# A change to a kernel

A Trainium2 kernel in raw Bass. Each change is traced through the code before it is run; then its result is given, and at the end why.

## The inputs

From the reference program:

~~~python
D_MODEL = 1024
BATCH = 1
SEQ = 1024
DEPTH = 1
DEC_BATCH = 1
DEC_SEQ = 32
PAST_LEN = 1024
CHUNK = 64
N_HEADS = 16
N_KV_HEADS = 4
HEAD_DIM = 64
GROUP = N_HEADS // N_KV_HEADS
WINDOW = 128
N_BACK_CHUNKS = WINDOW // CHUNK
D_ATTN = N_HEADS * HEAD_DIM
D_KV = N_KV_HEADS * HEAD_DIM
D_LRU = D_MODEL
N_LRU_BLOCKS = 16
LRU_BLOCK = D_LRU // N_LRU_BLOCKS
LRU_C = 8.0
LRU_CONV_W = 4
D_FF = 3 * D_MODEL
FFN_CONV_W = 3
N_BRANCH = 2
D_IN = 2 * D_LRU + D_ATTN + 2 * D_KV + N_BRANCH * D_MODEL
IN_SPLITS = [D_LRU, 2 * D_LRU, 2 * D_LRU + D_ATTN, 2 * D_LRU + D_ATTN + D_KV, 2 * D_LRU + D_ATTN + 2 * D_KV]
EPS = 1e-6
NEG = -1e30
kernel_name = "hawk_swa_sink_convffn_stream"
~~~

The reference program's inputs, by name, type and shape:

~~~text
x_prompt: float32 [1, 1024, 1024]
x_sample: float32 [1, 32, 1024]
state_lru_conv: float32 [1, 1, 3, 1024]
state_lru_h: float32 [1, 1, 1024]
cache_k: float32 [1, 1, 128, 4, 64]
cache_v: float32 [1, 1, 128, 4, 64]
state_ffn_conv: float32 [1, 1, 2, 3072]
g_mix: float32 [1, 1024]
w_in: float32 [1, 1024, 5632]
b_gate: float32 [1, 2048]
w_lru_conv: float32 [1, 4, 1024]
b_lru_conv: float32 [1, 1024]
w_lru_a: float32 [1, 16, 64, 64]
b_lru_a: float32 [1, 1024]
w_lru_i: float32 [1, 16, 64, 64]
b_lru_i: float32 [1, 1024]
lru_lambda: float32 [1, 1024]
g_q: float32 [1, 64]
g_k: float32 [1, 64]
attn_sink: float32 [1, 16]
w_br_lru: float32 [1, 1024, 1024]
w_br_attn: float32 [1, 1024, 1024]
w_out: float32 [1, 1024, 1024]
g_ffn: float32 [1, 1024]
w_up: float32 [1, 1024, 6144]
w_ffn_conv: float32 [1, 3, 3072]
b_ffn_conv: float32 [1, 3072]
w_down: float32 [1, 3072, 1024]
~~~

## The kernel

This version passes the check below. Parts that the changes do not touch are left out, as marked.

~~~python
from contextlib import ExitStack
import concourse.bass as bass
import numpy as np
from concourse import mybir
F32 = mybir.dt.float32
F32R = mybir.dt.float32r
ACT = mybir.ActivationFunctionType
ALU = mybir.AluOpType
AXX = mybir.AxisListType.X
P = 128
DM, SEQ, DSEQ, PAD = 1024, 1024, 32, 4
NKV, HD, CHUNK, WIN = 4, 64, 64, 128
DFF = 3 * DM
KT = DM // P
# ... lines 15 to 17 left out
CHUNKS = [(0, 354), (354, 354), (708, 352)]
# ... lines 19 to 24 left out
PAIR_B = PAIR_G + KT // 2
PAIR_R = PAIR_B + KT // 2
PAIR_G0 = PAIR_R + KT
PAIR_O = PAIR_G0 + KT
PAIR_F = PAIR_O + KT // 2
FFN_PARTS = FT // KT
PAIRS_PER_PART = KT + KT // 2
NPAIR = PAIR_F + FFN_PARTS * PAIRS_PER_PART
NSLOT = 2 * NPAIR
def out_before(p):
    return 3 * (p if p <= PAIR_V else p - 1)
X_ACT = dict(R=out_before(PAIR_B))
# ... lines 37 to 43 left out
Y_DVE = dict(B=3, G0=3 + 3 * KT // 2)
Y_DVE["O"] = Y_DVE["G0"] + 3
Y_DVE["F"] = Y_DVE["O"] + 3 * KT // 2
START = 4
NORM_BLOCKS = [(n, min(P * b, cn - P)) for n, (_, cn) in enumerate(CHUNKS) for b in range(3)]
UP, DOWN = 3 * KT, 3 * KT // 2
X_END = X_DVE["F"] + FFN_PARTS * DOWN
Y_END = Y_DVE["F"] + FFN_PARTS * (UP + DOWN)
VEC = {}
# ... lines 53 to 59 left out
class Count:
    def __init__(self, sem):
        self.sem, self.n, self.turns = sem, 0, []
# ... lines 63 to 67 left out
        for i, k, _ in self.turns:
# ... lines 69 to 72 left out
    def leave(self, trips):
        _, k, start = self.turns.pop()
        assert self.n - start == k, (self.n - start, k)
        self.n = start + k * trips
def build(nc, xT, W, wab, vecs, mats, kc, vc, yT, o_lconv, o_h, o_fconv, o_kp, o_ks, o_vp, o_vs):
    ctx = ExitStack()
    with ctx:
        def sem(name):
            return ctx.enter_context(nc.semaphore(name))
# ... lines 82 to 92 left out
        FULL = [P, KT, T]
        x_hi, _ = place("x_hi", FULL, F32R)
        x_lo, _ = place("x_lo", FULL, F32R)
# ... lines 96 to 98 left out
        resid = sb("resid", FULL, F32, at_c)
        sqsum = sb("sqsum", FULL, F32, at_d)
        merged = sb("merged", FULL, F32, at_e)
# ... lines 102 to 107 left out
        k_sq = [resid[:, 4, :], resid[:, 5, :]]
        kG = [merged[:, 4, :], merged[:, 7, :]]
        pt = sb("pt", [P, 2, 4 * P], F32, at_e + 6 * T * 4)
        kout = sb("kout", [P, 2, WIN + DSEQ], F32, at_e + (5 * T * 4 + 31) // 32 * 32)
        w_raw, w_hi, w_lo = [], [], []
# ... lines 113 to 119 left out
        ident, ones, bones = mat[:, 0, :], mat[:, 1, :], mat[:, 2, :]
# ... lines 121 to 140 left out
        def ta(name, shape):
            size = 4 * int(np.prod(shape[1:]))
            t = sb(name, shape, F32, at[0])
            at[0] += (size + 31) // 32 * 32
            assert at[0] <= end
            return t
        vtok = ta("vtok", [P, SEQ // P + 1, 2 * P])
        prA = ta("prA", [P, 4, 2 * P])
        prB = ta("prB", [P, 4, 2 * P])
        prS = ta("prS", [P, 2, 2 * P])
        kcs = ta("kcs", [P, 2, WIN])
        vcs = ta("vcs", [P, 2 * P])
        rq = ta("rq", [P, 2, 2, 2 * NC + 2])
        nrq = ta("nrq", [P, 2, 2, 2 * NC + 2])
        small = [ta(f"small{i}", [P, 6, 4]) for i in range(2)]
        at = [tr]
        GB = ta("GB", [P, FFN_HIST + T])
        GC = [ta(f"GC{i}", [P, 354]) for i in range(3)]
        GV = [ta(f"GV{i}", [P, 354]) for i in range(3)]
        at = [tr]
# ... lines 161 to 167 stand in the diff
        def V(name, i=0, n=1):
            a, _ = VEC[name]
            return vec[:, a + i:a + i + n]
        def VD(name, i, n=1):
            a, _ = VEC[name]
            return vec[:, bass.ds(i + a, n)]
        def row(t, k, c0, cn):
            if isinstance(k, int):
                return t[:, k, c0:c0 + cn]
            return t[:, bass.ds(k, 1), c0:c0 + cn].rearrange("p a n -> p (a n)")
        def cols(c0, n):
            return slice(c0, c0 + n) if isinstance(c0, int) else bass.ds(c0, n)
        s_vec = sem("tables_loaded")
        s_x = [sem(f"x_loaded{i}") for i in range(2 * len(CHUNKS))]
        s_cache = sem("cache_loaded")
        s_xres = [sem(f"residual_x_loaded{k}") for k in range(2)]
        s_wab = sem("lru_gate_weights_loaded")
        wx_loaded, wy_loaded = sem("wx_loaded"), sem("wy_loaded")
        wx_ready, wy_ready = sem("wx_ready"), sem("wy_ready")
        w_hi_done = sem("w_hi_done")
        x_done, y_done = sem("x_done"), sem("y_done")
        x_act, y_act = sem("x_freed_by_act"), sem("y_freed_by_act")
        x_dve, y_dve = sem("x_freed_by_dve"), sem("y_freed_by_dve")
        act_c, dve_c = sem("act_chain"), sem("dve_chain")
# ... lines 192 to 198 stand in the diff
        a_kc, a_qs, a_qrt, a_S, a_stat, a_exp, a_nrm, a_T, a_ev, a_O, a_hi, a_lo = (
            sem(f"att_{x}") for x in ("cached_k_scaled", "q_sums", "q_roots", "scores", "stats", "exp", "normalised", "transposed",
                                      "p_copied", "out", "hi", "lo"))
        r_fix, r_x0, r_xc, r_ps, r_tanh, r_sqa, r_om, r_root, r_h, r_z, r_hi, r_lo = (
            sem(f"lru_{x}") for x in ("history", "x0", "xc", "psum", "tanh", "a_squared", "one_minus_a2", "root", "h",
                                      "z", "hi", "lo"))
        m_mrg, m_hi, m_lo = sem("merged"), sem("merged_hi"), sem("merged_lo")
        f_fix, f_c0, f_conv, f_gelu, f_hi, f_lo = (
            sem(f"ffn_{x}") for x in ("history", "c0", "conv", "gelu", "hi", "lo"))
        s_out = sem("outputs_stored")
        s_own = [sem(f"own_{x}") for x in ("pool", "pe", "act")]
# ... lines 210 to 234 left out
        SUMS_BANK, SUMS_COL = (6, 3), (0, 2 * P)
# ... lines 236 to 257 left out
                work[-1][1].append(i % KT)
            return work
        def filled_in(g):
            return [c for c, ks in fill_of(g) if ks[-1] == KT - 1]
        LAST_CHUNKS = [chunk_of(PAIR_G, c) for c in range(3 * G_TILES + 1, 3 * KT)]
        @block.sync
        def _(sp):
            for n, (c0, cn) in enumerate(CHUNKS):
# ... lines 266 to 276 stand in the diff
                for s, (done, loaded) in enumerate(((x_done, wx_loaded), (y_done, wy_loaded))):
                    sp.wait_ge(done, i * 3 + 3)
                    sp.dma_start(w_raw[s][:, :], W[bass.ds(i * 2 + (2 + s), 1)].rearrange("a p n -> (a p) n")).then_inc(loaded, 16)
            sp.wait_ge(r_lo, START + 3 * KT)
            sp.dma_start(o_lconv, st_lconv[:, :, :, :]).then_inc(s_out, 16)
            sp.dma_start(o_h, st_h[:, :, :]).then_inc(s_out, 16)
            sp.wait_ge(f_lo, 3 * FT)
            sp.dma_start(o_fconv, st_fconv[:, :, :, :]).then_inc(s_out, 16)
            for k in range(KT):
                sp.wait_ge(x_dve if k % 2 == 0 else y_dve, (X_END if k % 2 == 0 else Y_END) - 3 * (KT // 2 - 1 - k // 2))
                sp.dma_start(yT[k], resid[:, k, :]).then_inc(s_out, 16)
            sp.wait_ge(s_out, 16 * (6 + 3 + KT))
        @block.gpsimd
        def _(pool):
            def split(p, slots=(0, 1)):
                for s in slots:
                    loaded, ready = ((wx_loaded, wx_ready), (wy_loaded, wy_ready))[s]
                    pool.wait_ge(loaded, p * 16 + 16)
                    if not isinstance(p, int):
                        pool.sem_inc(s_own[0], 1)
                    nc.gpsimd.tensor_scalar(w_hi[s][:, :], w_raw[s][:, :], 1.0, 0.0, ALU.mult, ALU.add).then_inc(w_hi_done, 1)
                    pool.wait_ge(w_hi_done, p * 2 + (s + 1))
# ... lines 299 to 319 stand in the diff
        def _(pe):
            def chunk(s, n, hi, lo, before=None, to=None, ks=range(KT)):
                cc, cn = CHUNKS[n]
                out = bank[3 * s + n if to is None else to]
                for k in ks:
                    if before is not None:
                        before(k)
                    for j, (w, x) in enumerate(((w_hi, hi), (w_hi, lo), (w_lo, hi))):
                        last = nc.tensor.matmul(out[:, 0:cn], w[s][:, k * P:(k + 1) * P], x[:, k, cc:cc + cn],
                                                start=(k == 0 and j == 0), stop=(k == KT - 1 and j == 2))
                if ks[-1] == KT - 1:
                    last.then_inc(x_done if s == 0 else y_done, 1)
            def tile(s, i, p0, hi, lo, free=None, freed=None, before=None, after=None):
                pe.wait_ge(wx_ready if s == 0 else wy_ready, i + (p0 + 1))
                for n, (c0, cn) in enumerate(CHUNKS):
                    if free is not None:
                        pe.wait_ge(free, freed + (n - 2))
                    chunk(s, n, hi, lo, None if before is None else lambda k: before(n, k))
                    if after is not None:
                        after(n)
            def loop_tiles(p0, trips, hix, lox, hiy, loy, fx, x0, fy, y0):
                with pe.Fori(0, trips) as i:
                    tile(0, i, p0, hix, lox, fx, i * 3 + x0)
                    tile(1, i, p0, hiy, loy, fy, i * 3 + y0)
            def last_row(sem_, value):
                def before(n, k):
                    if k == KT - 1:
# ... lines 347 to 353 stand in the diff
                last.then_inc(n_ps, 1)
            def norm_spread(which, n):
                pe.wait_ge(n_dg, 3 * which + n + 1)
# ... lines 357 to 379 stand in the diff
                pe.wait_ge((x_act, y_act)[a], c + 1)
                if m > 1:
                    pe.wait_ge(h_rt, m - 1)
                nc.tensor.matmul(bank[6 + m % 2][:, 0:cn], bones, k_sq[a][:, c0:c0 + cn], start=True, stop=True).then_inc(h_ps, 1)
            def key_sums(a):
                def before(n, k):
                    for c in ((0, 1) if (n, k) == (0, 0) else (2,) if (n, k) == (0, KT // 2) else ()):
                        key_sum(a, c)
                return before
            def v_half(tt, s):
                t0 = tt * P if tt < SEQ // P else T - P
                to = bank[tt % 6]
                for k in range(4 * s, 4 * s + 4):
                    for j, (w, x) in enumerate(((w_hi, x_hi), (w_hi, x_lo), (w_lo, x_hi))):
                        last = nc.tensor.matmul(to[:, 0:2 * P], x[:, k, t0:t0 + P], w[s][:, (k % 4) * 2 * P:(k % 4 + 1) * 2 * P],
                                                start=(k == 0 and j == 0), stop=(k == KT - 1 and j == 2))
                return last
            def query_sums(a, b):
                for u in range(units_of(b)):
# ... lines 399 to 401 left out
                    last = nc.tensor.matmul(bank[SUMS_BANK[a]][:, at:at + 2], sq, bones[:, 0:P:HD], start=True, stop=True)
                if b == NC:
                    last.then_inc(a_qs, 1)
            def scores(g):
# ... lines 406 to 412 left out
                lo = max(0, b - 2) * CHUNK
                for u in range(units_of(b)):
                    for e in range(2):
                        rows = slice(64 * e, 64 * e + 64)
                        q = queries(q_rows[a], e, b, u)
                        if b == NC:
                            nc.tensor.matmul(bank[4 + e][:, 0:DSEQ], q, kG[a][rows, SMP:T], start=True, stop=True)
                            last = nc.tensor.matmul(bank[4 + e][:, DSEQ:DSEQ + WIN], q, kcs[rows, a, :], start=True, stop=True)
                        else:
                            n = keys_of(b)[1]
                            last = nc.tensor.matmul(bank[4 + e][:, u * 192:u * 192 + n], q, kG[a][rows, lo:lo + n], start=True, stop=True)
                last.then_inc(a_S, 1)
            def transposes(g):
# ... lines 426 to 429 left out
                for i, (c0, kn, _) in enumerate(groups_of(b)):
                    for v in range(2 * units_of(b)):
                        last = nc.tensor.transpose(bank[6 + i][0:kn, v * P:v * P + P], pr_of(b)[:, v, c0:c0 + kn], ident)
                last.then_inc(a_T, 1)
            def product(g):
                a, b = block_of(g)
                groups = groups_of(b)
# ... lines 437 to 440 left out
                for e in range(2):
                    ch = slice(a * P + 64 * e, a * P + 64 * e + 64)
                    for i, (_, kn, m) in enumerate(groups):
                        v = vcs[0:kn, ch] if m is None else vtok[0:kn, m, ch]
                        last = nc.tensor.matmul(bank[3][64 * e:64 * e + 64, 0:n], v, pt[0:kn, i, e * n:e * n + n],
                                                start=(i == 0), stop=(i == len(groups) - 1))
                last.then_inc(a_O, 1)
            def beside(s, p, n, ks):
                if ks[0] == 0:
                    if n == 0:
                        pe.wait_ge(wx_ready if s == 0 else wy_ready, p + 1)
                    if s == 1:
                        pe.wait_ge(x_act, out_before(p) + n + 1)
                    elif p == PAIR_Q1:
                        pe.wait_ge(v_free, 7 + n)
                    else:
                        pe.wait_ge(y_act, out_before(p) + n - 2)
                chunk(s, n, x_hi, x_lo, to=n, ks=ks)
# ... lines 459 to 468 stand in the diff
            for tt in range(6):
                pe.wait_ge(*((x_act, out_before(2) + tt + 1) if tt < 3 else (y_act, out_before(2) + tt - 2)))
                v_half(tt, 0)
            pe.wait_ge(wy_ready, PAIR_V + 1)
            for tt in range(3):
                v_half(tt, 1).then_inc(v_done, 1)
            pe.wait_ge(h_rt, 6)
            for tt in range(6, 9):
# ... lines 477 to 493 left out
            for g in range(1, BLOCKS):
# ... lines 495 to 498 left out
                if g in SUMS_AT:
                    pe.wait_ge(x_act, out_before(PAIR_G))
                    pe.wait_ge(y_act, out_before(PAIR_G))
# ... lines 502 to 514 left out
            def gated(p0, stage, between=None, second=None, before=None):
# ... lines 516 to 521 left out
                if before is not None:
                    pe.wait_ge(r_lo, START + 3 * (KT - 1))
# ... lines 524 to 530 left out
            def lru_gates(j, n):
                cn = CHUNKS[n][1]
                pe.wait_ge(r_xc, j * 3 + (n + 1))
                pe.wait_ge(r_tanh, j * 3 + (START + n))
                nc.tensor.matmul(bank[6][:, 0:cn], wabs[:, 0, :], XC[n][:, 0:cn], start=True, stop=True)
                nc.tensor.matmul(bank[7][:, 0:cn], wabs[:, 1, :], XC[n][:, 0:cn], start=True, stop=True).then_inc(r_ps, 1)
# ... lines 537 to 549 left out
            gated(PAIR_G0, "G0", gates_first, gates_later, last_row(r_lo, START + 3 * (KT - 1)))
            pe.wait_ge(m_lo, KT - 1)
            tile(0, 0, PAIR_O, x_hi, x_lo, x_dve, X_DVE["O"], before=last_row(m_lo, KT - 1))
            tile(1, 0, PAIR_O, x_hi, x_lo, y_dve, Y_DVE["O"])
            loop_tiles(PAIR_O + 1, KT // 2 - 2, x_hi, x_lo, x_hi, x_lo, x_dve, X_DVE["O"] + 3, y_dve, Y_DVE["O"] + 3)
            last_o = 3 * (KT // 2 - 1)
            tile(0, 0, PAIR_F - 1, x_hi, x_lo, x_dve, X_DVE["O"] + last_o)
            def norm_begins(n, k):
                if (n, k) == (1, KT - 3):
                    norm_sums(1, 0)
                elif (n, k) == (2, 3):
                    norm_spread(1, 0)
# ... lines 562 to 570 stand in the diff
                pe.wait_ge(x_act, f * UP + (X_ACT["F"] + UP))
                pe.sem_inc(s_own[1], 1)
                with pe.Fori(0, KT // 2) as j:
                    pair = f * PAIRS_PER_PART + j
                    tile(0, pair, PAIR_F + KT, act_hi, act_lo, x_dve, f * DOWN + j * 3 + X_DVE["F"],
# ... lines 576 to 582 stand in the diff
            with pe.Fori(0, FFN_PARTS - 1) as i:
                f = i + 1
                pe.wait_ge(x_dve, f * DOWN + X_DVE["F"])
                pe.sem_inc(s_own[1], 1)
                with pe.Fori(0, KT) as j:
                    up(f, j)
                down(f)
        @block.scalar
        def _(act):
            A = nc.scalar.activation
            def wait(sem_, value):
                act.wait_ge(sem_, value)
                act.sem_inc(s_own[2], 1)
# ... lines 596 to 606 stand in the diff
                    kk = slice(h * KT // 2, (h + 1) * KT // 2)
                    act.wait_ge(s_x[2 * n + h], 16)
                    A(merged[:, kk, c0:c0 + cn], resid[:, kk, c0:c0 + cn], ACT.Square).then_inc(n_sq, 1)
            act.sem_inc(r_tanh, START)
            act.wait_ge(s_eps, 1)
            A(warm[:, :], epsc[:, 0:1], ACT.Sqrt)
# ... lines 613 to 625 stand in the diff
            def head_out(s, p, n, to, square, b):
                c0, cn = CHUNKS[n]
                act.wait_ge(x_done if s == 0 else y_done, 3 * p + n + 1)
                A(to[:, c0:c0 + cn], bank[b][:, 0:cn], ACT.Copy)
                A(square[:, c0:c0 + cn], bank[b][:, 0:cn], ACT.Square).then_inc(x_act if s == 0 else y_act, 1)
            def key_root(a, c):
                c0, cn = CHUNKS[c]
                m = 3 * a + c
                act.wait_ge(h_ps, m + 1)
                if m > 2:
                    act.wait_ge(h_rdy, m - 2)
                A(irms[:, c0:c0 + cn], bank[6 + m % 2][:, 0:cn], ACT.Sqrt, bias=epsc[:, 0:1], scale=1.0 / HD).then_inc(h_rt, 1)
            def v_out(tt):
                act.wait_ge(*((v_done, tt + 1) if tt < 6 else (y_done, 3 * PAIR_V + tt - 5)))
                A(vtok[:, tt, :], bank[tt % 6][:, 0:2 * P], ACT.Copy).then_inc(v_free, 1)
            def query_root(a):
                act.wait_ge(a_qs, a + 1)
                sums = bank[SUMS_BANK[a]][:, SUMS_COL[a]:SUMS_COL[a] + 4 * NC + 2].rearrange("p (u e) -> p e u", e=2)
                A(rq[:, a, :, 0:2 * NC + 1], sums, ACT.Sqrt, bias=epsc[:, 1:2]).then_inc(a_qrt, 1)
            def exps(g):
# ... lines 646 to 648 left out
                for v in range(nu):
                    e, u = (v // 2, v % 2) if nu == 4 else (v, 0)
                    A(pr_of(b)[:, v, at:at + keys], bank[4 + e][:, u * 192:u * 192 + keys], ACT.Exp,
                      bias=sm[:, 1, v:v + 1], scale=rq[:, a, e, 2 * b + u:2 * b + u + 1], accum_out=sm[:, 4, v:v + 1])
                act.wait_ge(a_sink, g + 1)
                A(sm[:, 3, 0:nu], sm[:, 2, 0:nu], ACT.Exp).then_inc(a_exp, 1)
            def att_hi(g):
                a, b = block_of(g)
                cn = DSEQ if b == NC else CHUNK
                act.wait_ge(a_O, g + 1)
                A(c_hi[:, 4 * a:4 * a + 4, columns(b)], bank[3][:, 0:4 * cn].rearrange("p (t r) -> p r t", r=4),
                  ACT.Copy).then_inc(a_hi, 1)
            def gate_out(s, p, n):
                c0, cn = CHUNKS[n]
                j = GATES[2 * (p - PAIR_G) + s]
# ... lines 664 to 672 stand in the diff
                for s in range(2):
                    for n in range(3):
                        r_ = 2 * (p - 1) + s
                        head_out(s, p, n, q_rows[0][:, :, r_], q_sq[0][:, :, r_], 3 * s + n)
            for tt in range(6):
                v_out(tt)
            query_root(0)
            act.wait_ge(h_rdy, 6)
# ... lines 681 to 768 left out
            with act.Fori(0, KT - 1) as j:
                wait(r_xc, j * 3 + 3)
                lru_u(j + 1)
                wait(r_lo, j * 3 + START)
# ... lines 773 to 780 left out
            act.wait_ge(r_lo, START + 3 * (KT - 1))
# ... lines 782 to 785 left out
            with act.Fori(0, KT - 1) as k:
                wait(m_mrg, k * 3 + 3)
                A(row(x_hi, k, 0, T), row(merged, k, 0, T), ACT.Copy, scale=0.5).then_inc(m_hi, 1)
            for n, (c0, cn) in enumerate(CHUNKS):
                act.wait_ge(m_mrg, 3 * (KT - 1) + n + 1)
                A(row(x_hi, KT - 1, c0, cn), row(merged, KT - 1, c0, cn), ACT.Copy, scale=0.5).then_inc(m_hi, 1)
# ... lines 792 to 796 left out
            def h_squares(i, s, n):
                (c0, cn), free, freed = CHUNKS[n], (x_dve, y_dve)[s], (X_DVE, Y_DVE)[s]["O"]
                wait(free, i * 3 + (freed + n + 1))
                A(row(merged, i * 2 + s, c0, cn), row(resid, i * 2 + s, c0, cn), ACT.Square).then_inc(n_sq, 1)
            with act.Fori(0, KT // 2 - 1) as i:
                for s in range(2):
                    for n in range(3):
                        h_squares(i, s, n)
            last = KT // 2 - 1
            for n in range(3):
                h_squares(last, 0, n)
# ... lines 808 to 822 stand in the diff
                    used = f * (UP + DOWN) + j * 3 + Y_DVE["F"]
                    ft = f * KT + j
                    for n, (c0, cn) in enumerate(CHUNKS):
                        act.wait_ge(x_done, p3 + (3 * PAIR_F + n + 1))
                        A(GB[:, FFN_HIST + c0:FFN_HIST + c0 + cn], bank[n][:, 0:cn], ACT.Copy).then_inc(x_act, 1)
                    wait(f_fix, ft + 1)
                    for n, (c0, cn) in enumerate(CHUNKS):
                        wait(y_dve, used + (n - 2))
                        A(GC[n][:, 0:cn], GB[:, FFN_HIST + c0:FFN_HIST + c0 + cn], ACT.Identity,
                          bias=VD("fconv_b", ft), scale=VD("fconv_w", ft * 3 + 2)).then_inc(f_c0, 1)
                    for n, (c0, cn) in enumerate(CHUNKS):
                        wait(f_conv, ft * 3 + (n + 1))
                        A(GC[n][:, 0:cn], GC[n][:, 0:cn], ACT.Gelu_apprx_tanh).then_inc(f_gelu, 1)
                    for n, (c0, cn) in enumerate(CHUNKS):
                        wait(y_dve, used + (n + 1))
                        A(row(act_hi, j, c0, cn), GV[n][:, 0:cn], ACT.Copy).then_inc(f_hi, 1)
        @block.vector
        def _(dve):
            D = nc.vector
            ch = Count(dve_c)
            def link(ins):
                ch.inc(ins)
                dve.wait_ge(dve_c, ch.value())
            def norm_scale(which, n):
                root, y, m, t = (nst[:, i, 6 * n:6 * n + 6] for i in range(4))
                dve.wait_ge(n_rt, 3 * which + n + 1)
                link(D.reciprocal(y, root))
                D.tensor_scalar(m, bank[n][:, 0:6], -0.5 / DM, -0.5 * EPS, ALU.mult, ALU.add)
                link(D.tensor_tensor(t, y, y, ALU.mult))
                link(D.tensor_tensor(t, t, m, ALU.mult))
                link(D.scalar_tensor_tensor(y, t, 1.5, y, ALU.add, ALU.mult))
# ... lines 854 to 897 stand in the diff
                ck = slice(c0, c0 + cn)
                dve.wait_ge(h_rt, 3 * a + c + 1)
                link(D.reciprocal(irms[:, ck], irms[:, ck]))
                link(D.scalar_tensor_tensor(kG[a][:, ck], kG[a][:, ck], V("g_k"), irms[:, ck], ALU.mult, ALU.mult))
                if c == 2:
                    D.tensor_copy(kout[:, a, 0:WIN], kG[a][:, SEQ - WIN:SEQ])
                    link(D.tensor_copy(kout[:, a, WIN:WIN + DSEQ], kG[a][:, SMP:T]))
                D.tensor_scalar(kG[a][:, ck], kG[a][:, ck], V("g_q"), None, ALU.mult).then_inc(h_rdy, 1)
            def query_scale(a):
                dve.wait_ge(a_qrt, a + 1)
                link(D.reciprocal(rq[:, a, :, 0:2 * NC + 1], rq[:, a, :, 0:2 * NC + 1]))
                link(D.tensor_scalar(nrq[:, a, :, 0:2 * NC + 1], rq[:, a, :, 0:2 * NC + 1], -1.0, None, ALU.mult))
                for t in (c_hi, d_lo):
                    D.memset(t[:, 4 * a:4 * a + 4, SEQ:SMP].bitcast(F32), 0.0)
            def stats(g):
# ... lines 913 to 926 left out
                D.tensor_tensor(sm[:, 2, 0:nu], sm[:, 1, 0:nu], negsink[:, sink0:sink0 + nu], ALU.subtract).then_inc(a_sink, 1)
            def normalise(g):
# ... lines 929 to 933 left out
                for v in range(nu):
                    last = D.tensor_scalar(pr_of(b)[:, v, at:at + keys], pr_of(b)[:, v, at:at + keys], sm[:, 5, v:v + 1], None, ALU.mult)
                last.then_inc(a_nrm, 1)
            def p_out(g):
                b = block_of(g)[1]
                groups, n = groups_of(b), 2 * units_of(b) * P
# ... lines 940 to 942 left out
                else:
                    for i, (_, kn, _) in enumerate(groups):
                        last = D.tensor_copy(pt[0:kn, i, 0:n], bank[6 + i][0:kn, 0:n])
# ... lines 946 to 1019 left out
            def lru_conv(j, n):
                c0, cn = CHUNKS[n]
                dve.wait_ge(r_x0, j * 3 + (n + 1))
                for tap in (2, 1, 0):
                    ins = D.scalar_tensor_tensor(XC[n][:, 0:cn], U[:, tap + c0:tap + c0 + cn], VD("conv_w", j * 4 + tap),
# ... lines 1025 to 1068 left out
            def join_lru(j, n, banks, freed):
                c0, cn = CHUNKS[n]
                D.scalar_tensor_tensor(GV[n][:, 0:cn], GG[n][:, 0:cn], 1.0, banks[n][:, 0:cn], ALU.add, ALU.mult).then_inc(freed, 1)
                dve.wait_ge(freed, Y_DVE["G0"] + n + 1 if freed is y_dve else j * 3 + (X_DVE["G0"] + n + 1))
                D.tensor_tensor(row(merged, j, c0, cn), row(merged, j, c0, cn), GV[n][:, 0:cn], ALU.add).then_inc(m_mrg, 1)
            joins(PAIR_G0, "G0", join_lru)
            with dve.Fori(0, KT - 1) as k:
                dve.wait_ge(m_hi, k + 1)
                D.scalar_tensor_tensor(row(x_lo, k, 0, T), row(merged, k, 0, T), 0.5, row(x_hi, k, 0, T).bitcast(F32),
                                       ALU.mult, ALU.subtract).then_inc(m_lo, 1)
            last_join(PAIR_G0, "G0", join_lru)
            for n, (c0, cn) in enumerate(CHUNKS):
                dve.wait_ge(m_hi, KT + n)
                D.scalar_tensor_tensor(row(x_lo, KT - 1, c0, cn), row(merged, KT - 1, c0, cn), 0.5,
                                       row(x_hi, KT - 1, c0, cn).bitcast(F32), ALU.mult, ALU.subtract).then_inc(m_lo, 1)
# ... lines 1084 to 1086 left out
            def h_out(i, s, n):
                (c0, cn), done, free = CHUNKS[n], (x_done, y_done)[s], (x_dve, y_dve)[s]
                dve.wait_ge(done, i * 3 + (3 * PAIR_O + n + 1))
                D.tensor_tensor(row(resid, i * 2 + s, c0, cn), bank[3 * s + n][:, 0:cn], row(sqsum, i * 2 + s, c0, cn),
                                ALU.add).then_inc(free, 1)
                dve.wait_ge(n_sq, i * 6 + (6 + 3 * s + n + 1))
                dve.wait_ge(n_acc, i * 6 + (START + 3 + 3 * s + n - 2))
                D.tensor_tensor(nacc[:, c0:c0 + cn], nacc[:, c0:c0 + cn], row(merged, i * 2 + s, c0, cn), ALU.add).then_inc(n_acc, 1)
            with dve.Fori(0, KT // 2 - 1) as i:
                for s in range(2):
                    for n in range(3):
                        h_out(i, s, n)
            last_i = KT // 2 - 1
            for n in range(3):
                h_out(last_i, 0, n)
# ... lines 1102 to 1116 stand in the diff
                with dve.Fori(0, KT) as j:
                    ch.enter(j, 3)
                    p3 = f * (3 * PAIRS_PER_PART) + j * 3
                    ft = f * KT + j
                    dve.wait_ge(x_act, f * UP + j * 3 + (X_ACT["F"] + 3))
                    for r, c0 in enumerate((SEQ, T)):
                        D.tensor_copy(st_fconv[:, bass.ds(ft, 1), r, :].rearrange("p a n -> p (a n)"), GB[:, c0:c0 + FFN_HIST])
                    D.tensor_copy(GB[:, SMP:SMP + FFN_HIST], VD("fconv0", ft * FFN_HIST, FFN_HIST)).then_inc(f_fix, 1)
                    for n, (c0, cn) in enumerate(CHUNKS):
                        dve.wait_ge(f_c0, ft * 3 + (n + 1))
                        for tap in (1, 0):
                            ins = D.scalar_tensor_tensor(GC[n][:, 0:cn], GB[:, tap + c0:tap + c0 + cn], VD("fconv_w", ft * 3 + tap),
# ... lines 1129 to 1132 left out
                    for n, (c0, cn) in enumerate(CHUNKS):
                        dve.wait_ge(f_gelu, ft * 3 + (n + 1))
                        dve.wait_ge(y_done, p3 + (3 * PAIR_F + n + 1))
                        D.tensor_tensor(GV[n][:, 0:cn], GC[n][:, 0:cn], bank[3 + n][:, 0:cn], ALU.mult).then_inc(y_dve, 1)
                    for n, (c0, cn) in enumerate(CHUNKS):
                        dve.wait_ge(f_hi, ft * 3 + (n + 1))
                        D.tensor_tensor(row(act_lo, j, c0, cn), GV[n][:, 0:cn], row(act_hi, j, c0, cn).bitcast(F32),
                                        ALU.subtract).then_inc(f_lo, 1)
                    ch.leave(KT)
                ch.leave(FFN_PARTS)
                with dve.Fori(0, KT // 2) as i:
                    for s, (done, free) in enumerate(((x_done, x_dve), (y_done, y_dve))):
                        for n, (c0, cn) in enumerate(CHUNKS):
                            dve.wait_ge(done, f * (3 * PAIRS_PER_PART) + i * 3 + (3 * (PAIR_F + KT) + n + 1))
                            D.tensor_tensor(row(resid, i * 2 + s, c0, cn), row(resid, i * 2 + s, c0, cn), bank[3 * s + n][:, 0:cn],
                                            ALU.add).then_inc(free, 1)
# ... lines 1149 to 1153 left out
def kernel(**inputs):
# ... lines 1155 to 1160 left out
    rows = cat([np.arange(HD) + HD * h for h in order])
# ... lines 1162 to 1168 left out
    gate, up = (_tiles(w) for w in np.split(x["w_up"][0], 2, axis=1))
# ... lines 1170 to 1183 left out
    W = np.stack(slots)
# ... lines 1185 to 1227 left out
    def last(r_):
# ... lines 1229 to 1232 left out
~~~

## The check

Each version is built for the chip and then run in the instruction-level simulator with its race detector on. The run must end, and the outputs must be finite and agree with the reference within bounds. A version can fail by a data race, a semaphore race, a deadlock, NaN or inf, wrong values, a read of memory that it has not written, or a refusal by the build. The simulator fills memory that was never written with NaN and refuses most reads of bytes that still belong to an earlier tile.

## Change 1, to the kernel above

~~~diff
--- before.py
+++ after.py
@@ -161,7 +161,7 @@
         nacc = ta("nacc", [P, T])
         nst = ta("nst", [P, 4, 2 * len(NORM_BLOCKS)])
         dg = ta("dg", [P, len(NORM_BLOCKS), P])
-        ntmp = [ta(f"ntmp{i}", [P, 354]) for i in range(4)]
+        ntmp = [ta(f"ntmp{i}", [P, 354]) for i in range(KT)]
         bankpair = [ctx.enter_context(nc.psum_tensor(f"banks{b}", [P, 2, 512], F32)) for b in range(4)]
         bank = [bankpair[b // 2][:, b % 2, :] for b in range(8)]
         XB, YB = bank[0:3], bank[3:6]
@@ -192,7 +192,7 @@
         s_eps, s_exp_lam, s_lamc = sem("eps_set"), sem("exp_lambda"), sem("lambda_ready")
         n_sq, n_acc, n_ps, n_rt, n_dg, n_bc, n_f32, n_hi, n_lo = (
             sem(f"norm_{x}") for x in ("squares", "summed", "psum", "root", "diagonals", "broadcast", "f32", "hi", "lo"))
-        n_lop = sem("norm_lo_by_pool")
+        n_lop, s_zero = sem("norm_lo_by_pool"), sem("zeros_set")
         h_ps, h_rt, h_rdy = (sem(f"heads_norm_{x}") for x in ("psum", "root", "ready"))
         a_sink = sem("att_sink_less_top")
         v_done, v_free = sem("v_done"), sem("v_freed")
@@ -266,11 +266,12 @@
                 for h in range(2):
                     kk = slice(h * KT // 2, (h + 1) * KT // 2)
                     sp.dma_start(resid[:, kk, c0:c0 + cn], xT[kk, :, c0:c0 + cn].rearrange("k p n -> p k n")).then_inc(s_x[2 * n + h], 16)
+                if n == 1:
+                    sp.dma_start(w_raw[1][:, :], W[1]).then_inc(wy_loaded, 16)
                 if n == 0:
                     sp.dma_start(mat[:, :, :], mats).then_inc(s_vec, 16)
                     sp.dma_start(vec[:, :], vecs).then_inc(s_vec, 16)
                     sp.dma_start(w_raw[0][:, :], W[0]).then_inc(wx_loaded, 16)
-            sp.dma_start(w_raw[1][:, :], W[1]).then_inc(wy_loaded, 16)
             sp.dma_start(kcs[:, :, :], kc).then_inc(s_cache, 16)
             sp.dma_start(vcs[:, :], vc).then_inc(s_cache, 16)
             with sp.Fori(0, NPAIR - 1) as i:
@@ -299,21 +300,17 @@
                     nc.gpsimd.tensor_tensor(w_lo[s][:, :], w_raw[s][:, :], w_hi[s][:, :].bitcast(F32), ALU.subtract).then_inc(ready, 1)
             def norm(which):
                 for n, (c0, cn) in enumerate(CHUNKS):
-                    with pool.Fori(0, 2) as i:
-                        for h in range(1, 4):
-                            pool.wait_ge(n_hi, i * 4 + (KT * (3 * which + n) + h + 1))
-                            pool.sem_inc(s_own[0], 1)
-                            nc.gpsimd.tensor_tensor(row(x_lo, i * 4 + h, c0, cn), ntmp[h][:, 0:cn],
-                                                    row(x_hi, i * 4 + h, c0, cn).bitcast(F32), ALU.subtract).then_inc(n_lop, 1)
-            pool.sem_inc(n_lop, START)
-            split(0, (0,))
+                    for k in range(1, KT, 2):
+                        pool.wait_ge(n_hi, KT * (3 * which + n) + k + 1)
+                        nc.gpsimd.tensor_tensor(x_lo[:, k, c0:c0 + cn], ntmp[k][:, 0:cn],
+                                                x_hi[:, k, c0:c0 + cn].bitcast(F32), ALU.subtract).then_inc(n_lop, 1)
+            nc.gpsimd.memset(nacc[:, 0:512], 0.0).then_inc(s_zero, 1)
+            split(0)
             norm(0)
-            split(0, (1,))
             with pool.Fori(0, PAIR_F - 1) as i:
                 split(i + 1)
-            split(PAIR_F, (0,))
+            split(PAIR_F)
             norm(1)
-            split(PAIR_F, (1,))
             with pool.Fori(0, NPAIR - PAIR_F - 1) as i:
                 split(i + (PAIR_F + 1))
         @block.tensor
@@ -347,7 +344,7 @@
                         pe.wait_ge(sem_, value + (n + 1))
                 return before
             def norm_sums(which, n):
-                pe.wait_ge(n_acc, START + 3 * KT * which + n + 1)
+                pe.wait_ge(n_acc, START + 3 * KT + n + 1)
                 for b, (_, off) in enumerate(NORM_BLOCKS[3 * n:3 * n + 3]):
                     c0 = CHUNKS[n][0] + off
                     last = nc.tensor.matmul(bank[n][:, 2 * b:2 * b + 2], nacc[:, c0:c0 + P], ones[:, 0:2], start=True, stop=True)
@@ -357,23 +354,31 @@
                 for b, (_, off) in enumerate(NORM_BLOCKS[3 * n:3 * n + 3]):
                     last = nc.tensor.matmul(bank[6 + n % 2][:, off:off + P], ones, dg[:, 3 * n + b, :], start=True, stop=True)
                 last.then_inc(n_bc, 1)
-            def normed(which):
-                def before(n, k):
-                    if (n, k) == ((0, 0) if which else (0, KT // 2)):
-                        norm_spread(which, 1)
-                    if (n, k) == ((0, KT // 2) if which else (1, 0)):
-                        norm_sums(which, 2)
-                    if (n, k) == (1, KT // 2):
-                        norm_spread(which, 2)
-                    if k % 4 == 0:
-                        groups = 2 * (3 * which + n) + k // 4 + 1
-                        pe.wait_ge(n_lo, START + groups)
-                        pe.wait_ge(n_lop, START + 3 * groups)
+            def normed(which, n):
+                def before(k):
+                    done, each = (n_lo, n_lop)[k % 2], KT // 2 * (3 * which + n) + k // 2 + 1
+                    pe.wait_ge(done, each)
                 return before
+            def square_sums(n):
+                for h in range(2):
+                    pe.wait_ge(n_sq, 2 * n + h + 1)
+                    for k in range(h * KT // 2, (h + 1) * KT // 2):
+                        for b, (_, off) in enumerate(NORM_BLOCKS[3 * n:3 * n + 3]):
+                            c0 = CHUNKS[n][0] + off
+                            last = nc.tensor.matmul(bank[n][:, 2 * b:2 * b + 2], merged[:, k, c0:c0 + P], ones[:, 0:2],
+                                                    start=(k == 0 and b == 0), stop=(k == KT - 1 and b == 2))
+                last.then_inc(n_ps, 1)
+            def warm_up(n):
+                for _ in range(n):
+                    nc.tensor.matmul(bank[7][:, 0:512], nacc[:, 0:P], nacc[:, 0:512], start=True, stop=True)
+            pe.wait_ge(s_zero, 1)
+            warm_up(6)
             pe.wait_ge(s_vec, 32)
-            norm_sums(0, 0)
+            square_sums(0)
+            warm_up(2)
             norm_spread(0, 0)
-            norm_sums(0, 1)
+            square_sums(1)
+            warm_up(1)
             def key_sum(a, c):
                 c0, cn = CHUNKS[c]
                 m = 3 * a + c
@@ -459,10 +464,19 @@
             def fill(work):
                 for (s, p, n), ks in work:
                     beside(s, p, n, ks)
-            tile(0, 0, 0, x_hi, x_lo, before=normed(0))
-            tile(1, 0, 0, x_hi, x_lo, before=key_sums(0))
-            tile(0, 0, 1, x_hi, x_lo, x_act, out_before(1), before=key_sums(1))
-            tile(1, 0, 1, x_hi, x_lo, y_act, out_before(1))
+            pe.wait_ge(wx_ready, 1)
+            chunk(0, 0, x_hi, x_lo, normed(0, 0))
+            norm_spread(0, 1)
+            pe.wait_ge(wy_ready, 1)
+            chunk(1, 0, x_hi, x_lo)
+            square_sums(2)
+            chunk(0, 1, x_hi, x_lo, normed(0, 1))
+            norm_spread(0, 2)
+            chunk(1, 1, x_hi, x_lo)
+            chunk(0, 2, x_hi, x_lo, normed(0, 2))
+            chunk(1, 2, x_hi, x_lo)
+            tile(0, 0, 1, x_hi, x_lo, x_act, out_before(1), before=key_sums(0))
+            tile(1, 0, 1, x_hi, x_lo, y_act, out_before(1), before=key_sums(1))
             tile(0, 0, 2, x_hi, x_lo, x_act, out_before(2))
             tile(1, 0, 2, x_hi, x_lo, y_act, out_before(2))
             pe.wait_ge(wx_ready, PAIR_V + 1)
@@ -562,9 +576,9 @@
                 elif (n, k) == (2, KT - 1):
                     norm_sums(1, 1)
             tile(1, 0, PAIR_F - 1, x_hi, x_lo, y_dve, Y_DVE["O"] + last_o, before=norm_begins)
-            def up(f, j, before=None):
+            def up(f, j):
                 pair = f * PAIRS_PER_PART + j
-                tile(0, pair, PAIR_F, x_hi, x_lo, x_act, f * UP + j * 3 + X_ACT["F"], before=before)
+                tile(0, pair, PAIR_F, x_hi, x_lo, x_act, f * UP + j * 3 + X_ACT["F"])
                 tile(1, pair, PAIR_F, x_hi, x_lo, y_dve, f * (UP + DOWN) + j * 3 + Y_DVE["F"])
             def down(f):
                 pe.wait_ge(f_lo, f * (3 * KT) + 3 * (KT - 1))
@@ -576,7 +590,18 @@
                          before=last_row(f_lo, f * (3 * KT) + 3 * (KT - 1)))
                     tile(1, pair, PAIR_F + KT, act_hi, act_lo, y_dve, f * (UP + DOWN) + j * 3 + (Y_DVE["F"] + UP))
             pe.wait_ge(x_dve, X_DVE["F"])
-            up(0, 0, normed(1))
+            pe.wait_ge(wx_ready, PAIR_F + 1)
+            chunk(0, 0, x_hi, x_lo, normed(1, 0))
+            norm_sums(1, 2)
+            norm_spread(1, 1)
+            pe.wait_ge(wy_ready, PAIR_F + 1)
+            pe.wait_ge(y_dve, Y_DVE["F"])
+            chunk(1, 0, x_hi, x_lo)
+            chunk(0, 1, x_hi, x_lo, normed(1, 1))
+            norm_spread(1, 2)
+            chunk(1, 1, x_hi, x_lo)
+            chunk(0, 2, x_hi, x_lo, normed(1, 2))
+            chunk(1, 2, x_hi, x_lo)
             with pe.Fori(0, KT - 1) as j:
                 up(0, j + 1)
             down(0)
@@ -596,11 +621,11 @@
             def norm_root(which, n):
                 act.wait_ge(n_ps, 3 * which + n + 1)
                 A(nst[:, 0, 6 * n:6 * n + 6], bank[n][:, 0:6], ACT.Sqrt, bias=epsc[:, 0:1], scale=1.0 / DM).then_inc(n_rt, 1)
-            def norm_hi(which, n, i):
+            def norm_hi(which, n, ks=range(KT)):
                 c0, cn = CHUNKS[n]
-                for h in range(4):
-                    wait(n_f32, i * 4 + (KT * (3 * which + n) + h + 1))
-                    A(row(x_hi, i * 4 + h, c0, cn), ntmp[h][:, 0:cn], ACT.Copy).then_inc(n_hi, 1)
+                for k in ks:
+                    act.wait_ge(n_f32, KT * (3 * which + n) + k + 1)
+                    A(x_hi[:, k, c0:c0 + cn], ntmp[k][:, 0:cn], ACT.Copy).then_inc(n_hi, 1)
             def squares(n):
                 c0, cn = CHUNKS[n]
                 for h in range(2):
@@ -613,13 +638,14 @@
             squares(0)
             norm_root(0, 0)
             squares(1)
-            for n in range(3):
-                for i in range(2):
-                    norm_hi(0, n, i)
-                    if n < 2 and i == 0:
-                        norm_root(0, n + 1)
-                    if n == 0 and i == 0:
-                        squares(2)
+            norm_hi(0, 0, range(0, 2))
+            norm_root(0, 1)
+            norm_hi(0, 0, range(2, KT))
+            squares(2)
+            norm_hi(0, 1, range(0, 4))
+            norm_root(0, 2)
+            norm_hi(0, 1, range(4, KT))
+            norm_hi(0, 2)
             act.wait_ge(s_vec, 32)
             A(halfb[:, 0:2 * KT], V("bg_lru", 0, 2 * KT), ACT.Copy, scale=0.5)
             A(halfb[:, 2 * KT:4 * KT], V("b_a", 0, 2 * KT), ACT.Copy, scale=0.5)
@@ -664,9 +690,9 @@
                 act.wait_ge(x_done if s == 0 else y_done, 3 * p + n + 1)
                 A(merged[:, j, c0:c0 + cn], bank[n][:, 0:cn], ACT.Tanh, bias=halfb[:, KT + j:KT + j + 1],
                   scale=0.5).then_inc(x_act if s == 0 else y_act, 1)
-            for a, s in ((0, 0), (1, 1)):
-                for n in range(3):
-                    head_out(s, 0, n, kG[a], k_sq[a], 3 * s + n)
+            for s, n in ((0, 0), (1, 0), (0, 1), (1, 1), (0, 2), (1, 2)):
+                head_out(s, 0, n, kG[s], k_sq[s], 3 * s + n)
+            for a in range(2):
                 for c in range(3):
                     key_root(a, c)
             for p in (1, 2):
@@ -808,15 +834,14 @@
             h_squares(last, 1, 0)
             norm_root(1, 0)
             h_squares(last, 1, 1)
-            norm_hi(1, 0, 0)
+            norm_hi(1, 0, range(0, 4))
             norm_root(1, 1)
             h_squares(last, 1, 2)
-            norm_hi(1, 0, 1)
-            norm_hi(1, 1, 0)
+            norm_hi(1, 0, range(4, KT))
+            norm_hi(1, 1, range(0, 4))
             norm_root(1, 2)
-            norm_hi(1, 1, 1)
-            for i in range(2):
-                norm_hi(1, 2, i)
+            norm_hi(1, 1, range(4, KT))
+            norm_hi(1, 2)
             with act.Fori(0, FFN_PARTS) as f:
                 with act.Fori(0, KT) as j:
                     p3 = f * (3 * PAIRS_PER_PART) + j * 3
@@ -854,44 +879,35 @@
                 for b in range(3):
                     last = D.tensor_scalar(dg[:, 3 * n + b, :], ident, y[:, 2 * b:2 * b + 1], None, ALU.mult)
                 last.then_inc(n_dg, 1)
-            def norm_rows(which, n, i):
+            def norm_rows(which, n, between=None):
                 (c0, cn), g = CHUNKS[n], "g_ffn" if which else "g_mix"
-                groups = 2 * (3 * which + n)
-                dve.wait_ge(n_bc, 3 * which + n + 1)
-                for h in range(4):
-                    if h > 0:
-                        dve.wait_ge(n_lop, i * 3 + (START + 3 * groups + h - 3))
-                    else:
-                        dve.wait_ge(n_lo, i + (START + groups))
-                    D.scalar_tensor_tensor(ntmp[h][:, 0:cn], row(resid, i * 4 + h, c0, cn), VD(g, i * 4 + h),
+                m = 3 * which + n
+                dve.wait_ge(n_bc, m + 1)
+                def lo(k):
+                    dve.wait_ge(n_hi, KT * m + k + 1)
+                    D.tensor_tensor(x_lo[:, k, c0:c0 + cn], ntmp[k][:, 0:cn], x_hi[:, k, c0:c0 + cn].bitcast(F32),
+                                    ALU.subtract).then_inc(n_lo, 1)
+                for k in range(KT):
+                    if m:
+                        dve.wait_ge((n_lo, n_lop)[k % 2], KT // 2 * (m - 1) + k // 2 + 1)
+                    D.scalar_tensor_tensor(ntmp[k][:, 0:cn], resid[:, k, c0:c0 + cn], V(g, k),
                                            bank[6 + n % 2][:, 0:cn], ALU.mult, ALU.mult).then_inc(n_f32, 1)
-                dve.wait_ge(n_hi, i * 4 + (4 * groups + 1))
-                D.tensor_tensor(row(x_lo, i * 4, c0, cn), ntmp[0][:, 0:cn],
-                                row(x_hi, i * 4, c0, cn).bitcast(F32), ALU.subtract).then_inc(n_lo, 1)
+                    if k in (2, 4, 6):
+                        lo(k - 2)
+                    if k == KT // 2 and between is not None:
+                        between()
+                lo(KT - 2)
             dve.sem_inc(x_dve, 3)
             dve.sem_inc(y_dve, 3)
-            dve.sem_inc(n_lo, START)
-            dve.sem_inc(n_acc, START)
+            dve.sem_inc(n_acc, START + 3)
             dve.sem_inc(r_lo, START)
             D.memset(epsc[:, 0:1], EPS)
             D.memset(epsc[:, 1:2], HD * EPS).then_inc(s_eps, 1)
             dve.wait_ge(s_vec, 32)
-            def x_sums(n):
-                c0, cn = CHUNKS[n]
-                dve.wait_ge(n_sq, 2 * n + 2)
-                for rows in (4, 2):
-                    link(D.tensor_tensor(merged[:, 0:rows, c0:c0 + cn], merged[:, 0:rows, c0:c0 + cn],
-                                         merged[:, rows:2 * rows, c0:c0 + cn], ALU.add))
-                D.tensor_tensor(nacc[:, c0:c0 + cn], merged[:, 0, c0:c0 + cn], merged[:, 1, c0:c0 + cn], ALU.add).then_inc(n_acc, 1)
-            x_sums(0)
             norm_scale(0, 0)
-            for n in range(3):
-                if n < 2:
-                    x_sums(n + 1)
-                norm_rows(0, n, 0)
-                if n < 2:
-                    norm_scale(0, n + 1)
-                norm_rows(0, n, 1)
+            norm_rows(0, 0, lambda: norm_scale(0, 1))
+            norm_rows(0, 1, lambda: norm_scale(0, 2))
+            norm_rows(0, 2)
             link(D.tensor_scalar(negsink[:, :], V("sink_p", 0, 12), -1.0, None, ALU.mult))
             def key_norm(a, c):
                 c0, cn = CHUNKS[c]
@@ -1102,15 +1118,12 @@
             h_out(last_i, 1, 0)
             norm_scale(1, 0)
             h_out(last_i, 1, 1)
-            norm_rows(1, 0, 0)
-            norm_scale(1, 1)
-            h_out(last_i, 1, 2)
-            norm_rows(1, 0, 1)
-            norm_rows(1, 1, 0)
-            norm_scale(1, 2)
-            norm_rows(1, 1, 1)
-            for i in range(2):
-                norm_rows(1, 2, i)
+            def next_scale():
+                norm_scale(1, 1)
+                h_out(last_i, 1, 2)
+            norm_rows(1, 0, next_scale)
+            norm_rows(1, 1, lambda: norm_scale(1, 2))
+            norm_rows(1, 2)
             link(D.memset(GB[:, 0:FFN_HIST], 0.0))
             with dve.Fori(0, FFN_PARTS) as f:
                 ch.enter(f, 3 * KT)
~~~

### Trace

1. Hunks in order.
   - `ntmp` goes from 4 to 8 tiles of [P, 354].
   - New semaphore `s_zero`.
   - The `w_raw[1]` load moves up, after the n == 1 x loads.
   - Pool: new `nacc` memset, both splits before `norm`, and odd rows only with `n_lop` from 0.
   - PE: `normed(which, n)`, `square_sums` into banks 0..2, `warm_up` into bank 7, and a chunk-interleaved first pair and FFN pair.
   - ACT: `norm_hi` takes `ks`, and `head_out` is interleaved.
   - DVE: `norm_rows` does even rows, `x_sums` goes away, `n_acc` is seeded with START + 3, and the seed of `n_lo` goes.

2. Row counts. Per m = 3*which + n, DVE raises `n_lo` at k = 0, 2, 4, 6 and Pool raises `n_lop` at k = 1, 3, 5, 7. PE waits 4m + k//2 + 1. For m=0, k=0 that is 1; for m=2, k=5 it is 11; for m=5, k=7 it is 24, and the totals are 24 each. Reuse of `ntmp[k]` at m=1, k=0 waits n_lo >= 1, and at m=5, k=7 waits n_lop >= 20. Each lo increment follows `n_hi`, so ACT has read the tile too. Exact.

3. Can the first norm stall? DVE does rows 0..4 and lo(0), lo(2), then `norm_scale(0, 1)`, which waits n_rt >= 2. ACT does `norm_hi(0, 0, range(0, 2))` and then `norm_root(0, 1)`, needing n_ps 2. PE raises it in `square_sums(1)`, right after `norm_spread(0, 0)`. But lo(2) needs n_hi 3, which ACT gives only after `norm_root(0, 1)`; that root needs nothing further from DVE, so it proceeds. For `norm_scale(0, 2)`, n_ps 3 comes after chunk(0,0) and chunk(1,0); these need only m=0 rows, `norm_spread(0, 1)` and `split(0)`, which now precedes Pool's `norm(0)`. No cycle.

4. The second norm. `norm_rows(1, 0)` runs rows 0..4, then `norm_scale(1, 1)` and `h_out(last_i, 1, 2)`. ACT does rows 0..3, the root, `h_squares(last, 1, 2)`, then rows 4..7. `h_out` raises y_dve before waiting on n_sq, so that pair turns. PE's `norm_sums(1, 2)` follows FFN chunk(0,0), whose last rows come after `h_out` on DVE. `n_acc`: 7 seeded plus 24 adds gives 31; the last wait is 4 + 24 + 3 = 31. It meets.

5. PSUM. `square_sums(0)` starts only at k=0, b=0. That clears the bank's bits, and columns 2..3 and 4..5 then overwrite at k=0 and accumulate for k=1..7, as the Trainium skill's PSUM page describes. Bank 7 warm-ups precede `norm_spread(0, 1)` on PE, and DVE reads bank 7 only after n_bc 2. chunk(0,2) writes bank 2 after `norm_spread(0, 2)`, whose n_dg follows DVE's read of bank 2. Key sums on banks 6 and 7 come after every n_lo of the first norm. No collision appears.

6. Does `head_out` overwrite something live? It writes `merged[:, 4]` and `merged[:, 7]`, columns 0..353, after x_done/y_done of chunk 0. `square_sums(0)` and its reads of those columns came earlier on PE, and `square_sums(2)` reads columns 708 up. `k_sq` is `resid[:, 4]` and `resid[:, 5]`, whose chunk-0 reads ended before chunk(0,0) could. The h_ps waits of `key_root` follow all six outputs. Safe.

7. Warm-up operands: PE reads `nacc[:, 0:512]` after `s_zero`, set by the Pool memset of the same columns. Written before read.

8. Space and aliasing of the longer `ntmp`. Before `nacc` stands `at = [tr]`. T is 1060, so `nacc` takes 4240, rounded to 4256; `nst` takes 288; `dg` takes 4608. `ntmp[0]` begins at tr + 9152. Each tile is 1416 rounded to 1440, so the set ended at 14912 and now ends at 20672. `ntmp[7]` holds bytes 19232 to 20648.

9. Which tiles share those bytes? The attention set: `vtok` 9216, `prA` 4096, `prB` 4096, `prS` 2048, which puts `kcs` at 19456..20480 and `vcs` at 20480..21504 from the set's start. The line setting `at` for that set is left out, though both other printed sets begin with `at = [tr]`. If it also begins at tr, `ntmp[7]` covers all of `kcs` and the first 168 bytes of `vcs`. The old end, 14912, lay clear of both.

10. Is that overlap ordered? SP issues `sp.dma_start(kcs[:, :, :], kc)` and `vcs` with no wait, after the x loads. DVE writes `ntmp[7]` for m=0 after n_bc 1, with no printed wait on `s_cache`; Pool and ACT read it likewise. At m=0 even the DVE wait on `n_lop` is skipped (`if m:`). The DMA page states that DMA completion is known only by its semaphore, so a queue position behind the x loads orders nothing. The DMA write and the DVE write would be unordered. Were the cache to land first, `ntmp[7]` would also destroy it before `scores` reads `kcs`.

11. Do the FFN tiles gain a fault? `GV[1]` occupies 10016..11432 and meets `ntmp[1]`, which Pool reads. DVE writes `GV[1]` after `f_gelu`; ACT gets there only after copying all three x banks, so after chunk(0,2), which waited n_lop 24. Closed. `GB` over `nacc` is closed because ACT's `norm_hi(1, 2)` depends on `norm_sums(1, 2)`.

12. Weighing: the semaphore counts, banks and issue orders hold. The one open place is `ntmp[7]` over `kcs` and `vcs`. It rests on the attention set starting at tr, which its shape and the repeated `at = [tr]` make likely but no printed line proves. A race detector would meet unordered writes during the first norm, before any wrong value reached an output. The forecast is a data race, with moderate confidence.

Verdict before the run: it fails with a data race (chance of passing: 35 in 100).

### Result

The version failed with a data race.

~~~text
RaceCondition: Single-core race (core 0)
WRITE(ntmp7_115) without proper synchronization with prior op WRITE(kcs_92) that updates cache_loaded to 16, but this WRITE only waited on cache_loaded >= 0. The prior op is SDMA packets on HWDGE queue of SP (qSPDynamicHW) engines 0,1,2,3,4,5,6,7,8,9,10,11,12,13,14,15 (#10 on engine 0).
Prior Instruction I-129 :  SP DMACopy out=[dt.float32@kcs_92_set:[[256, 128], [1, 256]]] in=[dt.float32@kc_set:[[256, 128], [1, 256]]] queue=qSPDynamicHW mode=Copy oob_is_err=True cce_op=AluOpType.bypass single_packet=False ant_dge_precooked=True  update:S[cache_loaded]+=16
Current Instruction I-6780 : DVE TensorScalarPtr out=[dt.float32@ntmp7_115_set:[[354, 128], [1, 354]]] in=[dt.float32@resid_54_set+7420:[[8480, 128], [1, 354]], dt.float32@vec_66_set+87:[[286, 128], [1, 1]], dt.float32@banks3_set:[[1024, 128], [1, 354]]] op0=AluOpType.mult reverse0=False op1=AluOpType.mult reverse1=False apply_transpose=False is_tensor_scalar_addr=False is_scalar_tensor_tensor=True is_tensor_tensor_scan=False negate_second_output=False  update:S[norm_f32]++1
~~~

## Trying a fix

Steps 9 and 10 found it: I-129 is SP's `kcs` load, raising `cache_loaded` to 16, and I-6780 is DVE's `ntmp7` write, waiting for 0. SP must wait before both cache loads until Pool's twelfth `n_lop` shows that `ntmp[7]` is finished in the first norm.

~~~diff
--- before.py
+++ after.py
@@ -273,4 +273,5 @@
                     sp.dma_start(vec[:, :], vecs).then_inc(s_vec, 16)
                     sp.dma_start(w_raw[0][:, :], W[0]).then_inc(wx_loaded, 16)
+            sp.wait_ge(n_lop, 3 * KT // 2)
             sp.dma_start(kcs[:, :, :], kc).then_inc(s_cache, 16)
             sp.dma_start(vcs[:, :], vc).then_inc(s_cache, 16)
~~~

Count 12 is Pool's read of `ntmp[7]` at m=2; through `n_hi` and `n_f32` it also covers ACT's read and DVE's write. Later `n_lop` increments are Pool's own, ordered after the counted ones. The first norm needs only loads issued before the wait, and SP's loop already needs `x_done` 3, itself behind count 12. The risk is an earlier reader of the cache or another tile under `ntmp[4]` to `ntmp[7]` in the left-out lines, both unlikely. Chance of passing: 84 in 100.

The patched version passed the check.

The run confirms that the single wait orders both cache loads after the first norm's last use of `ntmp[7]` and ends without a deadlock; the patched version was not run on a chip. It cures the fault, since it adds the missing order itself. It gives up starting the cache loads beside the first norm and keeps all of change 1. The forecast's words on left-out lines were a guess.

## Why change 1 failed

The deciding rule is that two writes to the same bytes need an order. The race detector applies it, and the Trainium skill's DMA page says that only the full completion count shows that the data has landed. Before the change the four tiles ended at 14912, below `kcs`, and that distance alone protected the same early load. A chip could be harmed: `ntmp[7]` can overwrite a landed cache, or a late load can corrupt the norm rows (not run).

The trace in hindsight. The forecast was right. Steps 8 to 10 decided it, and their numbers recount correctly. Step 9 rested on a left-out line, "If it also begins at tr"; the reported pair settles that `ntmp7` and `kcs` overlap, though not the 168 bytes in `vcs`. Step 11 used 10016 for `GV[1]`, which depends on the unprinted `FFN_HIST`. The patched version, with its one wait, supports the closed doubts about counts, deadlock and banks in the simulator only.

To carry over. When a change lengthens a scratch set placed at a hand-kept offset, add up its new end against every set that can reach the same bytes, and look for any access to the newly covered bytes that no wait orders either way, such as an early DMA.
